# A change to a kernel

A Trainium2 kernel in Tile for eight cores. Each change is traced through the code before it is run; then its result is given, and at the end why.

## The inputs

From the reference program:

~~~python
D_MODEL = 1024
BATCH = 1
SEQ = 512
DEPTH = 2
HEAD_DIM = 64
ROT_DIM = HEAD_DIM // 4
ROPE_THETA = 500000.0
A_Q_HEADS = 8
A_KV_HEADS = 2
A_WINDOW = 128
B_GROUPS = ((128, 1), (512, 4), (2048, 16))
N_B_GROUPS = 3
B_HEADS_PER_GROUP = 4
D_FF = 4 * D_MODEL
PLE_DIM = 256
N_BRANCHES = 2
LN_EPS = 1e-5
DEEPNORM_ALPHA = (2 * DEPTH) ** 0.25
DEEPNORM_BETA = (8 * DEPTH) ** -0.25
A_Q_W = A_Q_HEADS * HEAD_DIM
A_KV_W = A_KV_HEADS * HEAD_DIM
B_HEADS = N_B_GROUPS * B_HEADS_PER_GROUP
B_W = B_HEADS * HEAD_DIM
B_OUT_W = B_HEADS_PER_GROUP * HEAD_DIM
GATE_W = N_BRANCHES * D_MODEL
D_IN = A_Q_W + 2 * A_KV_W + 3 * B_W + GATE_W
IN_SPLITS = (A_Q_W, A_Q_W + A_KV_W, A_Q_W + 2 * A_KV_W,
             A_Q_W + 2 * A_KV_W + B_W, A_Q_W + 2 * A_KV_W + 2 * B_W,
             A_Q_W + 2 * A_KV_W + 3 * B_W)
kernel_name = "hybrid_gated_window_dilated_encoder"
~~~

The reference program's inputs, by name, type and shape, before any split over the cores:

~~~text
x: bfloat16 [1, 512, 1024]
p: bfloat16 [2, 1, 512, 256]
w_in: bfloat16 [2, 1024, 5120]
b_gate: bfloat16 [2, 2048]
a_sink: bfloat16 [2, 8]
w_branch_a: bfloat16 [2, 512, 1024]
w_branch_b: bfloat16 [2, 256, 1024]
w_out: bfloat16 [2, 1024, 1024]
ln1_g: bfloat16 [2, 1024]
ln1_b: bfloat16 [2, 1024]
w_up: bfloat16 [2, 1024, 4096]
w_down: bfloat16 [2, 4096, 1024]
w_ple_gate: bfloat16 [2, 1024, 1024]
b_ple_gate: bfloat16 [2, 1024]
w_ple: bfloat16 [2, 256, 1024]
ln2_g: bfloat16 [2, 1024]
ln2_b: bfloat16 [2, 1024]
~~~

## The kernel

This version passes the check below.

~~~python
import numpy as np
import ml_dtypes
from concourse import mybir
import contextlib
import concourse.bass as bass
BF = mybir.dt.bfloat16
HF = mybir.dt.float16
F32 = mybir.dt.float32
I32 = mybir.dt.int32
AF = mybir.ActivationFunctionType
OP = mybir.AluOpType
AX = ("core_a", "core_b", "hbm")
G = [list(range(8))]
D, SEQ, HD = 1024, 512, 64
ALPHA = float((2 * 2) ** 0.25)
EPS = 1e-5
NEG = -1e30
CH = 256
NC = SEQ // CH
def input_shard_spec():
    return {
        "w_branch_a": (None, None, AX),
        "w_branch_b": (None, None, AX),
        "w_out": (None, None, AX),
        "w_up": (None, None, AX),
        "w_down": (None, AX, None),
        "w_ple_gate": (None, None, AX),
        "w_ple": (None, None, AX),
    }
def _bf(a):
    return np.ascontiguousarray(a).astype(ml_dtypes.bfloat16)
def _tables():
    pos = np.arange(SEQ, dtype=np.float32)
    inv = np.float32(500000.0) ** (-np.arange(0, 16, 2, dtype=np.float32) / np.float32(16))
    ang = pos[:, None] * inv[None, :]
    cos, sin = np.cos(ang), np.sin(ang)
    c = np.ones((HD, SEQ), np.float32)
    s = np.zeros((HD, SEQ), np.float32)
    c[0:8], c[8:16] = cos.T, cos.T
    s[0:8], s[8:16] = sin.T, sin.T
    c, s = np.concatenate([c, c]), np.concatenate([s, s])
    rope = np.stack([c, s], axis=1)
    ropep = np.stack([rope[:, :, p::2] for p in range(2)])
    rm = np.zeros((128, 128), np.float32)
    for h in (0, 64):
        for d in range(8):
            rm[h + d + 8, h + d] = -1.0
            rm[h + d, h + d + 8] = 1.0
    ident = np.eye(128, dtype=np.float32)
    i, j = np.arange(128)[:, None], np.arange(128)[None, :]
    ma = np.zeros((128, 3, 128), np.float32)
    ma[:, 0][j < i] = NEG
    ma[:, 2][j > i] = NEG
    mb = np.zeros((2, 128, 2, 768), np.float32)
    n = np.arange(512)[None, :]
    for p in range(2):
        for e in range(2):
            row = p + 2 * e + 4 * i
            mb[p, :, e, 0:512][np.abs(row - n) > 64] = NEG
            mb[p, :, e, 512:640][np.abs(i - j) > 64] = NEG
            mb[p, :, e, 640:768][(i - j) % 4 != 0] = NEG
    return rope, ropep, rm, ident, ma, mb
def kernel(tc, ins, outs):
    nc = tc.nc
    rope, ropep, rm, ident_np, ma, mb = _tables()
    psp = nc.sync.partition_id()
    pdv = nc.vector.partition_id()
    pgp = nc.gpsimd.partition_id()
    ppe = nc.tensor.partition_id()
    par_gp = pgp % 2
    par_dv = pdv % 2
    par_pe = ppe % 2
    E = mybir.EngineType
    es = contextlib.ExitStack()
    es2 = contextlib.ExitStack()
    with es:
        K1 = es.enter_context(tc.sbuf_pool(name="const", bufs=1))
        WP = es.enter_context(tc.sbuf_pool(name="wts", bufs=1))
        XB = es.enter_context(tc.sbuf_pool(name="xb", bufs=1))
        TP = es.enter_context(tc.sbuf_pool(name="tmp", bufs=2))
        PM = es.enter_context(tc.psum_pool(name="pm", bufs=3))
        PU = es.enter_context(tc.psum_pool(name="pu", bufs=3))
        PT = es.enter_context(tc.psum_pool(name="pt", bufs=2))
        def mm_ps(shape=(128, 512), dt=F32):
            return PM.tile(list(shape), dt, name="mm", tag="mm")
        def u_ps(shape=(128, 512), dt=F32):
            return PU.tile(list(shape), dt, name="up", tag="up")
        def t_ps(shape, dt=HF):
            return PT.tile(list(shape), dt, name="tr", tag="tr")
        cnt = [0]
        def evict(out, in_):
            cnt[0] += 1
            if cnt[0] % 2:
                nc.scalar.activation(out, in_, AF.Copy)
            else:
                nc.vector.tensor_copy(out, in_)
        PACE = {"n": 0, "q": []}
        def hold(load, ref):
            tc.add_manual_dep(load.ins, ref.ins.name, mybir.DependencyInfo(mybir.DependencyClass.Sync, mybir.DependencyReason.DATA),
                              reason="keeps the DMA queue short for the exchanges")
        def ld(out, in_):
            x = nc.sync.dma_start(out=out, in_=in_)
            if PACE["n"] and len(PACE["q"]) >= PACE["n"]:
                hold(x, PACE["q"][-PACE["n"]])
            PACE["q"].append(x)
            return x
        def const(arr, name, dt=HF, eng=None):
            t = K1.tile(list(arr.shape), dt, name=name)
            a = _bf(arr) if dt == BF else arr.astype(np.float16)
            (eng or nc.sync).dma_start(out=t[:], in_=nc.inline_tensor(a, name="c_" + name)[:])
            return t
        es.enter_context(tc.manual_schedule(engines={E.PE, E.DVE, E.Activation, E.Pool, E.SP}))
        xnat = [XB.tile([128, 2, D], BF, name=f"dn{c}") for c in range(2)]
        for t in range(4):
            ld(out=xnat[t // 2][:, t % 2, :], in_=ins["x"][0, t * 128:(t + 1) * 128, :])
            if t == 0:
                identb = const(ident_np, "identb", BF)
        W = [dict() for _ in range(2)]
        def wtile(l, name, shape):
            W[l][name] = WP.tile(list(shape), BF, name=name)
            return W[l][name]
        def load_qkv(l):
            wq = wtile(l, "wq", [128, 8, 768])
            src = ins["w_in"][l].rearrange("(k p) n -> p k n", p=128)
            q0, k0, v0 = 768, 768 + 768, 768 + 1536
            h64 = (psp // 2) * 64
            kv64 = (psp // 4) * 64
            cols = [512 + kv64, k0 + h64, psp * 64, q0 + h64, 640 + kv64, v0 + h64,
                    k0 + 256 + h64, k0 + 512 + h64, q0 + 256 + h64, q0 + 512 + h64,
                    v0 + 256 + h64, v0 + 512 + h64]
            for i, c in enumerate(cols):
                ld(out=wq[:, :, i * 64:(i + 1) * 64], in_=src[:, :, bass.ds(c, 64)])
        def load_gates(l):
            wg = wtile(l, "wg", [128, 8, 256])
            src = ins["w_in"][l].rearrange("(k p) n -> p k n", p=128)
            for i in range(2):
                ld(out=wg[:, :, i * 128:(i + 1) * 128], in_=src[:, :, bass.ds(3072 + 1024 * i + psp * 128, 128)])
        def load_ple(l):
            wpl = wtile(l, "wpl", [128, 2, 128])
            ld(out=wpl[:], in_=ins["w_ple"][l].rearrange("(k p) n -> p k n", p=128))
            pn = wtile(l, "pn", [128, 4, 256])
            ld(out=pn[:], in_=ins["p"][l, 0].rearrange("(t p) n -> p t n", p=128))
        def load_mix(l):
            wa = wtile(l, "wa", [64, 8, 128])
            ld(out=wa[:], in_=ins["w_branch_a"][l].rearrange("(r p) n -> p r n", p=64))
            wb = wtile(l, "wb", [128, 4, 128])
            ld(out=wb[64:128], in_=ins["w_branch_b"][l].rearrange("(r p) n -> p r n", p=64))
            wo = wtile(l, "wo", [128, 8, 128])
            ld(out=wo[:], in_=ins["w_out"][l].rearrange("(k p) n -> p k n", p=128))
        def load_up(l):
            wu = wtile(l, "wu", [128, 8, 512])
            s = ins["w_up"][l].rearrange("(k p) n -> p k n", p=128)
            for k in range(0, 8, 2):
                ld(out=wu[:, k:k + 2, :], in_=s[:, k:k + 2, :])
            wg = wtile(l, "wpg", [128, 8, 128])
            ld(out=wg[:], in_=ins["w_ple_gate"][l].rearrange("(k p) n -> p k n", p=128))
        def load_down(l):
            wd = wtile(l, "wd", [128, 4, D])
            s = ins["w_down"][l].rearrange("(k p) n -> p k n", p=128)
            for k in range(4):
                ld(out=wd[:, k, :], in_=s[:, k, :])
        load_qkv(0)
        rmt = const(rm, "rmt", eng=nc.gpsimd)
        ropet = const(rope, "ropet", eng=nc.gpsimd)
        ropept = K1.tile([128, 2, 256], HF, name="ropept")
        nc.gpsimd.dma_start(out=ropept[:], in_=nc.inline_tensor(ropep.astype(np.float16), name="c_ropep")[bass.ds(par_gp, 1)].squeeze(0))
        ident = const(ident_np, "ident", eng=nc.gpsimd)
        mat = const(ma, "mat", BF, eng=nc.gpsimd)
        sink = K1.tile([128, 2], BF, name="sink")
        nc.gpsimd.dma_start(out=sink[:], in_=ins["a_sink"][:, bass.ds(pgp, 1)].rearrange("l o -> o l").partition_broadcast(128).squeeze(1))
        pv = K1.tile([128, 128], BF, name="pv")
        nc.gpsimd.memset(pv[:], 0.0)
        PCI = {}
        r = 0
        for nm in ("ln1_g", "ln1_b", "ln2_g", "ln2_b", "b_ple_gate", "b_gate"):
            n = 32 if nm == "b_gate" else 16
            nc.gpsimd.dma_start(out=pv[r:r + n, :], in_=ins[nm].rearrange("l (k p) -> (l k) p", p=128))
            PCI[nm] = r
            r += n
        mbt = K1.tile([128, 2, 768], BF, name="mbt")
        ld(out=mbt[:], in_=nc.inline_tensor(_bf(mb), name="c_mb")[bass.ds(psp % 2, 1)].squeeze(0))
        load_gates(0)
        load_ple(0)
        load_mix(0)
        load_up(0)
        onesh = K1.tile([128, 1], HF, name="onesh")
        nc.vector.memset(onesh[:], 1.0 / D)
        onesb = K1.tile([128, 1], BF, name="onesb")
        nc.vector.memset(onesb[:], 1.0 / D)
        zts = K1.tile([128, 2, 128], HF, name="zts")
        nc.vector.memset(zts[:], 0.0)
        snda = XB.tile([64, SEQ], HF, name="snda")
        sndb = XB.tile([128, 256], HF, name="sndb")
        osa = XB.tile([128, 4, 64], HF, name="osa")
        osb = XB.tile([128, 2, 128], HF, name="osb")
        nc.gpsimd.memset(osb[:], 0.0)
        nsink = K1.tile([128, 2], F32, name="nsink")
        nc.gpsimd.tensor_scalar_mul(nsink[:], sink[:], -1.0)
        QZ = {}
        for nm, z0, n in (("qa", 64, 512), ("q0", 0, 256), ("qb1", 64, 256), ("qb2", 0, 256)):
            QZ[nm] = K1.tile([128, n], HF, name=nm)
            nc.gpsimd.memset(QZ[nm][z0:z0 + 64, :], 0.0)
        GB = {}
        for nm, l in (("ln1", 0), ("ln2", 0), ("ln1", 1)):
            GB[(nm, l)] = K1.tile([128, 8, 2], BF, name=f"gb{nm}{l}")
        czs = K1.tile([128, 8, 128], HF, name="czs")
        nc.gpsimd.memset(czs[:], 0.0)
        gbrow = K1.tile([128, D], BF, name="gbrow")
        nc.gpsimd.memset(gbrow[:], 0.0)
        XC = [XB.tile([128, 8, CH], HF, name=f"x_z1{c}") for c in range(NC)]
        for c in range(NC):
            for k0 in range(0, 8, 2):
                tp = (t_ps, mm_ps, u_ps)[(c * 4 + k0 // 2) % 3]((128, 2, CH), BF)
                for k in range(2):
                    for t in range(2):
                        nc.tensor.transpose(tp[:, k, t * 128:(t + 1) * 128], xnat[c][:, t, (k0 + k) * 128:(k0 + k + 1) * 128], identb[:])
                evict(XC[c][:, k0:k0 + 2, :], tp[:])
        ax = XB.tile([128, SEQ], F32, name="ax0")
        KC = {}
        def params():
            nc.gpsimd.dma_start(out=gbrow[0:1, :], in_=ins["ln2_g"][1:2, :])
            nc.gpsimd.dma_start(out=gbrow[32:33, :], in_=ins["ln2_b"][1:2, :])
            pcp = t_ps([128, 128], BF)
            nc.tensor.transpose(pcp[:], pv[:], identb[:])
            pc = KC["pc"] = K1.tile([128, 128], F32, name="pc")
            nc.vector.tensor_copy(pc[:], pcp[:])
            ow = KC["ow"] = K1.tile([128, 14], F32, name="ow")
            nc.vector.tensor_copy(ow[:], pc[:, 0:112].rearrange("p (a k) -> p a k", k=8)[:, :, bass.ds(pdv, 1)].squeeze(2))
            hb = KC["hb"] = K1.tile([128, 6], F32, name="hb")
            nc.vector.tensor_scalar_mul(hb[:], ow[:, 8:14], 0.5)
            hg1 = KC["hg1"] = K1.tile([128, 2], F32, name="hg1")
            nc.vector.tensor_scalar_mul(hg1[:], ow[:, 0:2], 0.5)
            ag = KC["ag"] = K1.tile([128, 8], F32, name="ag")
            nc.vector.tensor_scalar_mul(ag[:], ow[:, 0:8], ALPHA)
            for c in range(NC):
                nc.gpsimd.tensor_scalar_mul(ax[:, c * CH:(c + 1) * CH], XC[c][:, bass.ds(pgp, 1), :].squeeze(1), ALPHA)
            for key, t in GB.items():
                g0, bb0 = PCI[key[0] + "_g"] + 8 * key[1], PCI[key[0] + "_b"] + 8 * key[1]
                nc.gpsimd.tensor_copy(t[:, :, 0], pc[:, g0:g0 + 8])
                nc.gpsimd.tensor_copy(t[:, :, 1], pc[:, bb0:bb0 + 8])
        OWN = {"ln1_g": 0, "ln1_b": 2, "ln2_g": 4, "ln2_b": 6}
        def own(nm, l):
            i = OWN[nm] + l
            return KC["ow"][:, i:i + 1]
        def csb(key, parts):
            n = sum(p[2] for p in parts) // 128
            ps = mm_ps([128, n, 2])
            m = 0
            for out, w, cols in parts:
                for c0 in range(0, cols, 128):
                    for k in range(8):
                        nc.tensor.matmul(ps[:, m, :], w[:, k, c0:c0 + 128], GB[key][:, k, :], start=(k == 0), stop=(k == 7))
                    m += 1
            nc.scalar.activation(czs[:, 0:n, 0], ps[:, :, 0], AF.Copy)
            nc.vector.tensor_copy(czs[:, 0:n, 32], ps[:, :, 1])
            CS["n"] = n
            CS["parts"] = parts
        CS = {}
        def csb_t():
            tp = t_ps([128, CS["n"], 128])
            for m in range(CS["n"]):
                nc.tensor.transpose(tp[:, m, :], czs[:, m, :], ident[:])
            m = 0
            for out, w, cols in CS["parts"]:
                evict(out[:, 0:cols].rearrange("p (a b) -> p a b", b=128), tp[:, m:m + cols // 128, :])
                m += cols // 128
        CC = {}
        def xfer(name, dst, src, **kw):
            sem = CC["sems"].pop()
            inc = CC["cc"].remote_dma_broadcast_einops(dst, src, remote_sem=sem, **kw)
            CC["cc"].wait_inc(sem, inc, acquire=[dst])
        def gather(name, src):
            dst = CC["bufs"][name]
            xfer(name, dst[:] if name != "ob" else dst[64:128], src, repeat="R p f -> S p R f")
            return dst
        LN = {}
        T = CH // 128
        SQ = {}
        def stats_sq(c, y):
            ys = TP.tile([128, CH], BF, name="ys")
            nc.scalar.activation(ys[:], y, AF.Square)
            SQ[c] = (y, ys)
        def stats_pe(tag, c):
            y, ys = SQ[c]
            ps = t_ps([128, 2 * T], F32)
            for i, (s_, o_) in enumerate(((y, onesh), (ys[:], onesb))):
                for t in range(T):
                    nc.tensor.matmul(ps[:, i * T + t:i * T + t + 1], s_[:, t * 128:(t + 1) * 128], o_[:], start=True, stop=True)
            st = TP.tile([128, 2 * T], F32, name="st")
            nc.scalar.activation(st[:], ps[:], AF.Copy)
            gather(f"sg{tag}{c}", st[:])
        def stats_dve(tag, c):
            sg = CC["bufs"][f"sg{tag}{c}"]
            sm = TP.tile([128, 2 * T], F32, name="sm")
            nc.vector.reduce_sum(sm[:], sg[:].rearrange("p r f -> p f r"), axis=mybir.AxisListType.X)
            v = TP.tile([128, T], F32, name="v")
            t1 = TP.tile([128, T], F32, name="nt")
            w = TP.tile([128, T], F32, name="nw")
            vr = TP.tile([128, T], F32, name="nvr")
            r = TP.tile([128, T], F32, name="nr")
            rc = XB.tile([128, T], F32, name=f"rc{tag}{c}")
            rh = XB.tile([128, T], HF, name=f"rh{tag}{c}")
            nc.vector.scalar_tensor_tensor(t1[:], sm[:, 0:T], -1.0, sm[:, 0:T], OP.mult, OP.mult)
            nc.vector.tensor_scalar_mul(zts[:, :, 0], sm[:, 0:T], -1.0)
            nc.vector.tensor_add(v[:], t1[:], sm[:, T:])
            nc.vector.tensor_scalar(v[:], v[:], 0.0, EPS, OP.max, OP.add)
            nc.vector.tensor_scalar(r[:].bitcast(I32), v[:].bitcast(I32), -0.5, 1597463007.0, OP.mult, OP.add)
            nc.vector.tensor_mul(vr[:], v[:], r[:])
            nc.vector.tensor_mul(w[:], vr[:], r[:])
            nc.vector.tensor_scalar(t1[:], w[:], 0.37486049, -1.25083632, OP.mult, OP.add)
            nc.vector.tensor_mul(t1[:], t1[:], w[:])
            nc.vector.scalar_tensor_tensor(rh[:], t1[:], 1.87597716, r[:], OP.add, OP.mult)
            nc.vector.scalar_tensor_tensor(zts[:, :, 32], t1[:], 1.87597716, vr[:], OP.add, OP.mult)
            nc.vector.scalar_tensor_tensor(rc[:], t1[:], 1.87597716, r[:], OP.add, OP.mult)
            LN[(tag, c)] = (None, None, None, rc, rh)
        def stats_bc(tag, c):
            rc, rh = LN[(tag, c)][3:]
            ms = XB.tile([128, CH], HF, name=f"ms{tag}{c}")
            nmu = rstd = None
            if tag != "f":
                nmu = XB.tile([128, CH], F32, name=f"mu{tag}{c}")
                rstd = XB.tile([128, CH], F32, name=f"rstd{tag}{c}")
                pb = mm_ps([128, 2, CH])
                for t in range(T):
                    tl = slice(t * 128, (t + 1) * 128)
                    nc.tensor.matmul(pb[:, 1, tl], zts[:, t, 0:1].to_broadcast([128, 128]), ident[:], start=True, stop=True)
                for t in range(T):
                    tl = slice(t * 128, (t + 1) * 128)
                    nc.tensor.matmul(pb[:, 0, tl], rh[:, t:t + 1].to_broadcast([128, 128]), ident[:], start=True, stop=True)
            tp = t_ps([128, CH])
            for t in range(T):
                nc.tensor.transpose(tp[:, t * 128:(t + 1) * 128], zts[:, t, :], ident[:])
            nc.scalar.activation(ms[:], tp[:], AF.Copy)
            if tag != "f":
                nc.vector.tensor_copy(rstd[:], pb[:, 0, :])
                nc.scalar.activation(nmu[:], pb[:, 1, :], AF.Copy)
            LN[(tag, c)] = (nmu, rstd, ms, rc)
        def normed(out, y, ln, g, b):
            nmu, rstd, ms, rc = ln
            nc.gpsimd.tensor_add(out, y, nmu[:])
            nc.gpsimd.tensor_mul(out, out, rstd[:])
            nc.gpsimd.tensor_scalar(out, out, g, b, OP.mult, OP.add)
        axt = [ax, None]
        CSQ, CSG = None, None
        BUFS = {}
        class Layer:
            pass
        def open_layer(l):
            bufs = {}
            bufs["oa"] = XB.tile([64, 8, SEQ], HF, name="oa")
            bufs["ob"] = XB.tile([128, 8, 256], HF, name="ob")
            for c in range(NC):
                for nm in ("mx", "y"):
                    bufs[f"{nm}{c}"] = XB.tile([128, 8, CH], HF, name=f"x_{nm}{c}")
                bufs[f"r{c}"] = XB.tile([128, 8, CH], HF, name=f"x_r{c}")
                bufs[f"z{c}"] = XB.tile([128, 8, CH], HF, name=f"x_z{l}{c}")
                for t in ("a", "b" if l == 0 else "f"):
                    bufs[f"sg{t}{c}"] = XB.tile([128, 8, 2 * T], F32, name=f"sg{t}{c}")
            BUFS[l] = bufs
            CC["cc"] = es2.enter_context(tc.collective(replica_groups=G, shared_outs=[t[:] if n != "ob" else t[64:128] for n, t in bufs.items()], sems=14))
            CC["sems"] = list(CC["cc"].sems)
            CC["bufs"] = bufs
        QK = {}
        def qkv_tiles():
            QK["k1"] = XB.tile([128, SEQ], HF, name="k1")
            QK["k2"] = XB.tile([128, 256], HF, name="k2")
            QK["v1"] = XB.tile([128, 4, 128], HF, name="v1")
            QK["v2"] = XB.tile([128, 2, 128], HF, name="v2")
            QK["v2f"] = XB.tile([128, 256], HF, name="v2f")
        PR = {}
        def pgeo(g, c):
            nat = g < 3
            n = CH if nat else CH // 2
            os_ = slice(c * n, (c + 1) * n)
            pes = slice(0, CH) if nat else bass.ds(par_pe, 128, step=2)
            return nat, n, os_, pes
        def pmain(l, g, c):
            nat, n, os_, pes = pgeo(g, c)
            ps = PR["ps", g, c] = mm_ps()
            for k in range(8):
                KC["ref"] = nc.tensor.matmul(ps[:, 0:n], W[l]["wq"][:, k, g * 128:(g + 1) * 128], XC[c][:, k, pes],
                                             start=(k == 0), stop=(l == 0 and k == 7))
        def praw(l, g, c):
            nat, n, os_, pes = pgeo(g, c)
            ps = PR["ps", g, c]
            raw = PR["raw", g, c] = QK["v2f"][:, os_] if g == 5 else XB.tile([128, CH], HF, name=f"raw{(2 * g + c) % 4 if l == 0 else g % 3}")[:, 0:n]
            if l == 0:
                nc.scalar.activation(raw, ps[:, 0:n], AF.Copy)
            else:
                nmu, rstd, ms, rc = LN[("b", c)]
                nc.tensor.matmul(ps[:, 0:n], KC["csq"][:, g * 128:(g + 1) * 128], ms[:, pes], start=False, stop=True)
                if g == 2:
                    nc.scalar.activation(raw, ps[:, 0:n], AF.Copy)
                    return
                rs = rstd[:] if nat else rstd[:, bass.ds(par_dv, 128, step=2)]
                nc.vector.tensor_mul(raw, ps[:, 0:n], rs)
        def prope(l, g, c):
            nat, n, os_, pes = pgeo(g, c)
            raw = PR["raw", g, c]
            cs = slice(c * CH, (c + 1) * CH)
            if g == 2:
                tp = t_ps([128, 2, 128])
                for t in range(2):
                    nc.tensor.transpose(tp[:, t, :], raw[:, t * 128:(t + 1) * 128], ident[:])
                if l == 0:
                    nc.scalar.activation(QK["v1"][:, 2 * c:2 * c + 2, :], tp[:], AF.Copy)
                else:
                    for t in range(2):
                        nc.scalar.activation(QK["v1"][:, 2 * c + t, :], tp[:, t, :], AF.Copy, scale=LN[("b", c)][3][:, t:t + 1])
                return
            if g == 5:
                if c == NC - 1:
                    tp = t_ps([128, 2, 128])
                    for e in range(2):
                        nc.tensor.transpose(tp[:, e, :], QK["v2f"][:, e::2], ident[:])
                    nc.scalar.activation(QK["v2"][:], tp[:], AF.Copy)
                return
            pr = u_ps()
            nc.tensor.matmul(pr[:, 0:n], rmt[:], raw, start=True, stop=True)
            tab = ropet if nat else ropept
            t1 = TP.tile([128, CH], HF, name="t1")
            (nc.gpsimd if l else nc.vector).tensor_mul(t1[:, 0:n], raw, tab[:, 0, os_])
            t2 = TP.tile([128, CH], HF, name="t2")
            nc.vector.tensor_mul(t2[:, 0:n], pr[:, 0:n], tab[:, 1, os_])
            p2 = slice(c * 128, (c + 1) * 128)
            if g == 0:
                nc.vector.tensor_add(QK["k1"][:, cs], t1[:, 0:n], t2[:, 0:n])
            elif g == 1:
                nc.vector.tensor_add(QZ["qa"][0:64, cs], t1[0:64, 0:n], t2[0:64, 0:n])
                sl = bass.ds(par_dv, 128, step=2)
                nc.vector.tensor_add(QZ["q0"][64:128, p2], t1[64:128, sl], t2[64:128, sl])
            elif g == 3:
                nc.vector.tensor_add(QK["k2"][:, p2], t1[:, 0:n], t2[:, 0:n])
            else:
                nc.vector.tensor_add(QZ["qb1"][0:64, p2], t1[0:64, 0:n], t2[0:64, 0:n])
                nc.vector.tensor_add(QZ["qb2"][64:128, p2], t1[64:128, 0:n], t2[64:128, 0:n])
        GT = {}
        def gate(l, i, c):
            ps = mm_ps()
            for k in range(8):
                nc.tensor.matmul(ps[:, 0:CH], W[l]["wg"][:, k, i * 128:(i + 1) * 128], XC[c][:, k, :], start=(k == 0), stop=(l == 0 and k == 7))
            dst = GT["gt"][:, i, c * CH:(c + 1) * CH]
            b = KC["hb"][:, 2 + 2 * l + i:3 + 2 * l + i]
            if l == 0:
                nc.scalar.activation(dst, ps[:, 0:CH], AF.Tanh, bias=b, scale=0.5)
            else:
                nmu, rstd, ms, rc = LN[("b", c)]
                nc.tensor.matmul(ps[:, 0:CH], KC["csg"][:, i * 128:(i + 1) * 128], ms[:], start=False, stop=True)
                z = TP.tile([128, CH], F32, name="zg")
                nc.vector.tensor_mul(z[:], ps[:, 0:CH], rstd[:])
                nc.scalar.activation(dst, z[:], AF.Tanh, bias=b, scale=0.5)
        def ple_t(l, k):
            if k == 0:
                GT["pT"] = XB.tile([128, 2, SEQ], HF, name="pT")
            tp = t_ps([128, 512], BF)
            for t in range(4):
                nc.tensor.transpose(tp[:, t * 128:(t + 1) * 128], W[l]["pn"][:, t, k * 128:(k + 1) * 128], identb[:])
            evict(GT["pT"][:, k, :], tp[:])
        def ple_mm(l):
            plh = GT["plh"] = XB.tile([128, SEQ], F32, name="plh")
            ps = mm_ps()
            for k in range(2):
                nc.tensor.matmul(ps[:], W[l]["wpl"][:, k, :], GT["pT"][:, k, :], start=(k == 0), stop=(k == 1))
            nc.scalar.activation(plh[:], ps[:], AF.Copy, scale=0.5)
        AT = {}
        def S_a(l, t):
            lo, hi = max(0, t - 1), min(4, t + 2)
            n = (hi - lo) * 128
            sp = u_ps()
            nc.tensor.matmul(sp[:, 0:n], QZ["qa"][:, t * 128:(t + 1) * 128], QK["k1"][:, lo * 128:hi * 128], start=True, stop=True)
            ss = XB.tile([128, 386], F32, name=f"ss{t}")
            nm = TP.tile([128, 1], F32, name="nm")
            mk = mat[:, lo - t + 1:hi - t + 1, :].rearrange("p a b -> p (a b)")
            nc.gpsimd.tensor_copy(ss[:, n:n + 1], nsink[:, l:l + 1])
            nc.vector.tensor_tensor_reduce(ss[:, 0:n], sp[:, 0:n], mk, -0.125, nsink[:, l:l + 1], OP.add, OP.min, nm[:])
            p_ = XB.tile([128, 386], HF, name=f"pa{t}")
            if t == 0:
                AT["dena"] = XB.tile([128, 4], F32, name="dena")
            nc.scalar.activation(p_[:, 0:n + 1], ss[:, 0:n + 1], AF.Exp, bias=nm[:], scale=-1.0, accum_out=AT["dena"][:, t:t + 1])
            AT["a", t] = (p_, lo, hi)
        def T_a(t, act=False):
            p_, lo, hi = AT["a", t]
            n = (hi - lo) * 128
            tp = t_ps([128, 384])
            for j in range(hi - lo):
                nc.tensor.transpose(tp[:, j * 128:(j + 1) * 128], p_[:, j * 128:(j + 1) * 128], ident[:])
            pt = XB.tile([128, 384], HF, name=f"pta{t}")
            if act:
                nc.scalar.activation(pt[:, 0:n], tp[:, 0:n], AF.Copy)
            else:
                nc.vector.tensor_copy(pt[:, 0:n], tp[:, 0:n])
            AT["pa", t] = pt
        def V_a(t):
            p_, lo, hi = AT["a", t]
            pt = AT["pa", t]
            op = AT["oa", t] = mm_ps([128, 64])
            for j in range(hi - lo):
                nc.tensor.matmul(op[:], pt[:, j * 128:(j + 1) * 128], QK["v1"][:, lo + j, 0:64], start=(j == 0), stop=(j == hi - lo - 1))
            den = AT["dena"][:, t:t + 1]
            nc.vector.reciprocal(den, den)
            nc.scalar.activation(osa[:, t, :], op[:], AF.Copy, scale=den)
        def O_a():
            tp = t_ps([64, 512])
            for t in range(4):
                nc.tensor.transpose(tp[:, t * 128:(t + 1) * 128], osa[:, t, :], ident[:])
            nc.scalar.activation(snda[:], tp[:], AF.Copy)
            gather("oa", snda[:])
        def O_b():
            tp = t_ps([128, 256])
            for e in range(2):
                nc.tensor.transpose(tp[:, e * 128:(e + 1) * 128], osb[:, e, :], ident[:])
            nc.vector.tensor_copy(sndb[64:128, :], tp[64:128, :])
            gather("ob", sndb[64:128, :])
        def S_b(e):
            cl = slice(e, 256, 2)
            sp = u_ps()
            nc.tensor.matmul(sp[:], QZ["q0"][:, cl], QK["k1"][:], start=True, stop=True)
            sp2 = mm_ps()
            nc.tensor.matmul(sp2[:, 0:128], QZ["qb1"][:, cl], QK["k2"][:, cl], start=True, stop=True)
            nc.tensor.matmul(sp2[:, 128:256], QZ["qb2"][:, cl], QK["k2"][:, cl], start=True, stop=True)
            ss = TP.tile([128, 768], F32, name="ssb")
            nm = TP.tile([128, 2], F32, name="nmb")
            nc.vector.tensor_tensor_reduce(ss[:, 0:512], sp[:], mbt[:, e, 0:512], -0.125, 3e38, OP.add, OP.min, nm[:, 0:1])
            nc.vector.tensor_tensor_reduce(ss[:, 512:768], sp2[:, 0:256], mbt[:, e, 512:768], -0.125, nm[:, 0:1], OP.add, OP.min, nm[:, 1:2])
            p_ = TP.tile([128, 768], HF, name="pb")
            den = TP.tile([128, 1], F32, name="denb")
            nc.scalar.activation(p_[:], ss[:], AF.Exp, bias=nm[:, 1:2], scale=-1.0, accum_out=den[:, 0:1])
            AT["b", e] = (p_, den)
        def T_b(e):
            p_, den = AT["b", e]
            tp = t_ps([128, 768])
            for j in range(6):
                nc.tensor.transpose(tp[:, j * 128:(j + 1) * 128], p_[:, j * 128:(j + 1) * 128], ident[:])
            pt = TP.tile([128, 768], HF, name="ptb")
            nc.vector.reciprocal(den[:, 0:1], den[:, 0:1])
            nc.vector.tensor_copy(pt[:], tp[:])
            AT["pb", e] = pt
        def V_b(e):
            p_, den = AT["b", e]
            pt = AT["pb", e]
            op = mm_ps([128, 64])
            for j in range(6):
                v = QK["v1"][:, j, 64:128] if j < 4 else QK["v2"][:, e, (j - 4) * 64:(j - 3) * 64]
                nc.tensor.matmul(op[:], pt[:, j * 128:(j + 1) * 128], v, start=(j == 0), stop=(j == 5))
            nc.scalar.activation(osb[:, e, 64:128], op[:], AF.Copy, scale=den[:, 0:1])
        MA = {}
        def mix_a(l, c):
            pa = u_ps()[:, 0:CH]
            for R in range(8):
                nc.tensor.matmul(pa, W[l]["wa"][:, R, :], CC["bufs"]["oa"][:, R, c * CH:(c + 1) * CH], start=(R == 0), stop=(R == 7))
            m1 = MA[c] = XB.tile([128, CH], F32, name=f"m1{c}")
            nc.vector.scalar_tensor_tensor(m1[:], GT["gt"][:, 0, c * CH:(c + 1) * CH], 1.0, pa, OP.add, OP.mult)
        def mix_b(l, c):
            pb = mm_ps()
            pbv = pb[:, 0:CH].rearrange("m (i e q) -> m q e i", e=2, q=2)
            for q in range(2):
                for h in range(4):
                    R = 2 * h + q
                    rhs = CC["bufs"]["ob"][64:128, R, :].rearrange("p (e i) -> p e i", e=2)[:, :, c * 64:(c + 1) * 64]
                    nc.tensor.matmul(pbv[:, q], W[l]["wb"][64:128, h, :], rhs, start=(h == 0), stop=(h == 3))
            m2 = TP.tile([128, CH], F32, name="m2")
            nc.vector.scalar_tensor_tensor(m2[:], GT["gt"][:, 1, c * CH:(c + 1) * CH], 1.0, pb[:, 0:CH], OP.add, OP.mult)
            mx = XB.tile([128, CH], HF, name=f"mx{c}")
            nc.vector.tensor_add(mx[:], MA[c][:], m2[:])
            gather(f"mx{c}", mx[:])
        Y, AXG = {}, {}
        def make_axg(l, c):
            if c == 0:
                AXG[l] = XB.tile([128, SEQ], F32, name="axg")
            cs = slice(c * CH, (c + 1) * CH)
            nc.gpsimd.tensor_scalar_mul(AXG[l][:, cs], axt[l][:, cs], own("ln1_g", l))
        WO = {}
        def wout_main(l, c):
            cs = slice(c * CH, (c + 1) * CH)
            M = CC["bufs"][f"mx{c}"]
            ps = WO[c] = mm_ps()
            for k in range(8):
                nc.tensor.matmul(ps[:, 0:CH], W[l]["wo"][:, k, :], M[:, k, :], start=(k == 0), stop=(k == 7))
        def wout_fin(l, c):
            cs = slice(c * CH, (c + 1) * CH)
            ps = WO[c]
            yg = XB.tile([128, CH], HF, name=f"yg{c}")
            nc.vector.scalar_tensor_tensor(yg[:], ps[:, 0:CH], KC["hg1"][:, l:l + 1], AXG[l][:, cs], OP.mult, OP.add)
            gather(f"y{c}", yg[:])
            y = Y[c] = XB.tile([128, CH], HF, name=f"y{c}")
            nc.vector.scalar_tensor_tensor(y[:], ps[:, 0:CH], 0.5, axt[l][:, cs], OP.mult, OP.add)
            stats_sq(c, y[:])
        UP, U, PG = {}, {}, {}
        def up_main(l, c, j):
            ps = UP[c, j] = u_ps()
            X = CC["bufs"][f"y{c}"]
            for i in range(2):
                f = 2 * j + i
                for k in range(8):
                    KC["ref"] = nc.tensor.matmul(ps[:, i * CH:(i + 1) * CH], W[l]["wu"][:, k, f * 128:(f + 1) * 128], X[:, k, :], start=(i == 0 and k == 0), stop=False)
        def up_fin(l, c):
            nmu, rstd, ms, rc = LN[("a", c)]
            u = U[c] = XB.tile([128, 4, CH], HF, name=f"u{c}")
            for j in range(2):
                ps = UP[c, j]
                for i in range(2):
                    f = 2 * j + i
                    nc.tensor.matmul(ps[:, i * CH:(i + 1) * CH], KC["csu"][:, f * 128:(f + 1) * 128], ms[:], start=False, stop=(i == 1))
                rr = TP.tile([128, 2, CH], HF, name="rr")
                nc.vector.scalar_tensor_tensor(rr[:], ps[:].rearrange("p (a b) -> p a b", a=2), 0.0,
                                               rstd[:].unsqueeze(1).to_broadcast([128, 2, CH]), OP.max, OP.mult)
                nc.scalar.activation(u[:, 2 * j:2 * j + 2, :], rr[:], AF.Square)
        def pg_main(l, c):
            ps = PG[c] = mm_ps()
            X = CC["bufs"][f"y{c}"]
            for k in range(8):
                nc.tensor.matmul(ps[:, 0:CH], W[l]["wpg"][:, k, :], X[:, k, :], start=(k == 0), stop=False)
        def pg_fin(l, c):
            nmu, rstd, ms, rc = LN[("a", c)]
            ps = PG[c]
            nc.tensor.matmul(ps[:, 0:CH], KC["csp"][:], ms[:], start=False, stop=True)
            z = TP.tile([128, CH], F32, name="zp")
            nc.vector.tensor_mul(z[:], ps[:, 0:CH], rstd[:])
            th = PG["th", c] = XB.tile([128, CH], F32, name=f"th{c}")
            nc.scalar.activation(th[:], z[:], AF.Tanh, bias=KC["hb"][:, l:l + 1], scale=0.5)
        REST, RESTG = {}, {}
        def rest_a(l, c):
            cs = slice(c * CH, (c + 1) * CH)
            if c == 0:
                REST[l] = XB.tile([128, SEQ], F32, name="rest")
                RESTG[l] = XB.tile([128, SEQ], F32, name="restg")
            normed(REST[l][:, cs], Y[c][:], LN[("a", c)], KC["ag"][:, l:l + 1], KC["ag"][:, 2 + l:3 + l])
        def rest_b(l, c):
            cs = slice(c * CH, (c + 1) * CH)
            r = REST[l][:, cs]
            th = PG["th", c]
            nc.vector.scalar_tensor_tensor(th[:], th[:], 1.0, GT["plh"][:, cs], OP.add, OP.mult)
            nc.gpsimd.tensor_add(r, r, th[:])
            nc.gpsimd.tensor_scalar_mul(RESTG[l][:, cs], r, own("ln2_g", l))
        def down_g(l, c):
            dn = XB.tile([128, 8, CH], HF, name=f"dn{c}")
            for S in range(0, 8, 2):
                ps = mm_ps()
                for i in range(2):
                    for f in range(4):
                        nc.tensor.matmul(ps[:, i * CH:(i + 1) * CH], W[l]["wd"][:, f, (S + i) * 128:(S + i + 1) * 128], U[c][:, f, :], start=(f == 0), stop=(f == 3))
                evict(dn[:, S:S + 2, :].rearrange("p a b -> p (a b)"), ps[:])
                if S < 6:
                    yield
            rv = CC["bufs"][f"r{c}"]
            xfer(f"r{c}", rv[:], dn[:], rearrange="R p S f -> S p R f")
            yield
        Z = {}
        def red(l, c):
            cs = slice(c * CH, (c + 1) * CH)
            rv = CC["bufs"][f"r{c}"]
            ps = mm_ps()
            for R in range(8):
                nc.tensor.matmul(ps[:, 0:CH], ident[:], rv[:, R, :], start=(R == 0), stop=(R == 7))
            zg = XB.tile([128, CH], HF, name=f"zg{c}")
            nc.vector.scalar_tensor_tensor(zg[:], ps[:, 0:CH], own("ln2_g", l), RESTG[l][:, cs], OP.mult, OP.add)
            gather(f"z{c}", zg[:])
            z = Z[c] = XB.tile([128, CH], HF, name=f"z{c}")
            nc.vector.tensor_add(z[:], ps[:, 0:CH], REST[l][:, cs])
            stats_sq(c, z[:])
        OT = {}
        def out_main(c, t):
            X = CC["bufs"][f"z{c}"]
            for h in range(2):
                ps = OT[c, t, h] = (mm_ps, u_ps)[t]()
                for k in range(4):
                    nc.tensor.matmul(ps[:, k * 128:(k + 1) * 128], X[:, 4 * h + k, t * 128:(t + 1) * 128], ident[:], start=(k == 0), stop=False)
        def out_fin(c, t):
            nmu, rstd, ms, rc = LN[("f", c)]
            if t == 0:
                OT["o", c] = XB.tile([128, 2, D], BF, name=f"dn{c}")
            ot = OT["o", c][:, t, :]
            for h in range(2):
                ps = OT[c, t, h]
                nc.tensor.matmul(ps[:], ms[:, t * 128:(t + 1) * 128], gbrow[:, h * 512:(h + 1) * 512], start=False, stop=True)
                o = ot[:, h * 512:(h + 1) * 512]
                if h == 0:
                    nc.scalar.activation(o, ps[:], AF.Copy, scale=rc[:, t:t + 1])
                else:
                    nc.vector.tensor_scalar_mul(o, ps[:], rc[:, t:t + 1])
            r0 = c * CH + t * 128
            nc.sync.dma_start(out=outs[0][0, r0:r0 + 128, :], in_=ot)
        KC["csq"] = K1.tile([128, 768], HF, name="csq")
        KC["csg"] = K1.tile([128, 256], HF, name="csg")
        KC["csu"] = K1.tile([128, 512], HF, name="csu")
        KC["csp"] = K1.tile([128, 128], HF, name="csp")
        def run(g, n=99):
            for _ in range(n):
                if next(g, "end") == "end":
                    return
        open_layer(0)
        qkv_tiles()
        seq = [(g, c) for g in range(6) for c in range(NC)]
        extra = {5: lambda: S_a(0, 0), 6: lambda: S_a(0, 1), 7: lambda: (S_a(0, 2), T_a(0)), 8: lambda: (S_a(0, 3), T_a(1)),
                 9: lambda: (V_a(0), T_a(2)), 10: lambda: (V_a(1), prope(0, 4, 1)), 11: lambda: (S_b(0), T_a(3), S_b(1), V_a(2))}
        for i, (g, c) in enumerate(seq):
            pmain(0, g, c)
            praw(0, g, c)
            if 2 <= i < 11:
                prope(0, *seq[i - 2])
            if i == 7:
                params()
            if i in extra:
                extra[i]()
        GT["gt"] = XB.tile([128, 2, SEQ], HF, name="gt")
        for l in range(2):
            first = l == 0
            last = l == 1
            csu = lambda: csb(("ln1", l), ((KC["csu"], W[l]["wu"], 512), (KC["csp"], W[l]["wpg"], 128)))
            csq = lambda: csb(("ln2", 0), ((KC["csq"], W[1]["wq"], 768), (KC["csg"], W[1]["wg"], 256)))
            if first:
                prope(0, 5, 1); V_a(3)
                gate(0, 0, 0); T_b(0); O_a(); T_b(1); gate(0, 1, 0); V_b(0); V_b(1)
                gate(0, 0, 1)
            else:
                gate(1, 0, 1); V_b(0); V_b(1)
            O_b()
            make_axg(l, 0); make_axg(l, 1)
            mix_a(l, 0)
            mix_a(l, 1)
            gate(l, 1, 1)
            mix_b(l, 0)
            mix_b(l, 1)
            csu()
            ple_t(l, 0); ple_t(l, 1)
            csb_t()
            wout_main(l, 0)
            wout_fin(l, 0)
            wout_main(l, 1)
            stats_pe("a", 0)
            wout_fin(l, 1)
            ple_mm(l)
            stats_pe("a", 1)
            up_main(l, 0, 0)
            if first:
                load_down(0)
                hold(PACE["q"][-4], KC["ref"])
                load_qkv(1)
                load_gates(1)
                PACE["n"] = 2
                load_ple(1)
                load_mix(1)
            up_main(l, 0, 1)
            stats_dve("a", 0)
            stats_bc("a", 0)
            rest_a(l, 0)
            pg_main(l, 0)
            up_fin(l, 0)
            pg_fin(l, 0)
            rest_b(l, 0)
            up_main(l, 1, 0)
            run(down_g(l, 0))
            stats_dve("a", 1)
            up_main(l, 1, 1)
            stats_bc("a", 1)
            rest_a(l, 1)
            pg_main(l, 1)
            up_fin(l, 1)
            pg_fin(l, 1)
            if first:
                load_up(1)
                csq()
            tb = "f" if last else "b"
            red(l, 0)
            if first:
                csb_t()
            d1 = down_g(l, 1)
            run(d1, 1)
            stats_pe(tb, 0)
            rest_b(l, 1)
            run(d1)
            if first:
                XC = [CC["bufs"][f"z{c}"] for c in range(NC)]
                qkv_tiles()
                axt[1] = XB.tile([128, SEQ], F32, name="ax0")
                GT["gt"] = XB.tile([128, 2, SEQ], HF, name="gt")
                load_down(1)
                stats_dve("b", 0)
                pmain(1, 0, 0); pmain(1, 1, 0)
                stats_bc("b", 0)
                praw(1, 0, 0); praw(1, 1, 0)
                pmain(1, 2, 0); prope(1, 0, 0)
                red(l, 1)
                praw(1, 2, 0); prope(1, 1, 0)
                pmain(1, 3, 0); prope(1, 2, 0)
                stats_pe("b", 1)
                praw(1, 3, 0)
                pmain(1, 4, 0); prope(1, 3, 0); praw(1, 4, 0)
                pmain(1, 5, 0); prope(1, 4, 0); praw(1, 5, 0)
                stats_dve("b", 1)
                S_a(1, 0)
                gate(1, 0, 0); gate(1, 1, 0)
                T_a(0, True)
                es2.close()
                pmain(1, 0, 1); V_a(0); pmain(1, 1, 1)
                stats_bc("b", 1)
                open_layer(1)
                praw(1, 0, 1); praw(1, 1, 1)
                pmain(1, 3, 1); prope(1, 0, 1); prope(1, 1, 1); praw(1, 3, 1)
                pmain(1, 4, 1); S_a(1, 1); S_a(1, 2); prope(1, 3, 1); praw(1, 4, 1)
                pmain(1, 2, 1); S_a(1, 3); prope(1, 4, 1); T_a(1, True); praw(1, 2, 1)
                S_b(0); S_b(1)
                pmain(1, 5, 1); prope(1, 2, 1); T_a(2); praw(1, 5, 1)
                V_a(1); T_a(3); T_b(0); V_a(2); V_a(3); T_b(1); prope(1, 5, 1); O_a()
                normed(axt[1][:, 0:CH], Z[0][:], LN[("b", 0)], KC["ag"][:, 4:5], KC["ag"][:, 6:7])
                normed(axt[1][:, CH:], Z[1][:], LN[("b", 1)], KC["ag"][:, 4:5], KC["ag"][:, 6:7])
            else:
                stats_dve("f", 0)
                out_main(0, 0); out_main(0, 1)
                stats_bc("f", 0)
                out_fin(0, 0); out_fin(0, 1)
                red(l, 1)
                stats_pe("f", 1)
                stats_dve("f", 1)
                out_main(1, 0); out_main(1, 1)
                stats_bc("f", 1)
                out_fin(1, 0); out_fin(1, 1)
                es2.close()
~~~

## The check

Each version is built for the chip and then run in the instruction-level simulator with its race detector on. The run must end, and the outputs must be finite and agree with the reference within bounds. A version can fail by a data race, a semaphore race, a deadlock, NaN or inf, wrong values, a read of memory that it has not written, or a refusal by the build. The simulator fills memory that was never written with NaN and refuses most reads of bytes that still belong to an earlier tile. Tile gives a tile its slot at its first write; tiles of one tag take their slots in the order in which the code first writes them, while other ready work may be reordered; a deadlock over slots is found when the kernel is built.

## Change 1, to the kernel above

~~~diff
--- before.py
+++ after.py
@@ -758,7 +758,6 @@
             up_fin(l, 1)
             pg_fin(l, 1)
             if first:
-                load_up(1)
                 csq()
             tb = "f" if last else "b"
             red(l, 0)
@@ -774,34 +773,37 @@
                 qkv_tiles()
                 axt[1] = XB.tile([128, SEQ], F32, name="ax0")
                 GT["gt"] = XB.tile([128, 2, SEQ], HF, name="gt")
-                load_down(1)
                 stats_dve("b", 0)
                 pmain(1, 0, 0); pmain(1, 1, 0)
                 stats_bc("b", 0)
-                praw(1, 0, 0); praw(1, 1, 0)
-                pmain(1, 2, 0); prope(1, 0, 0)
+                pmain(1, 2, 0)
+                praw(1, 0, 0); praw(1, 1, 0); praw(1, 2, 0)
                 red(l, 1)
-                praw(1, 2, 0); prope(1, 1, 0)
-                pmain(1, 3, 0); prope(1, 2, 0)
+                prope(1, 0, 0); pmain(1, 3, 0); prope(1, 1, 0)
                 stats_pe("b", 1)
-                praw(1, 3, 0)
-                pmain(1, 4, 0); prope(1, 3, 0); praw(1, 4, 0)
-                pmain(1, 5, 0); prope(1, 4, 0); praw(1, 5, 0)
+                praw(1, 3, 0); pmain(1, 4, 0); prope(1, 2, 0); praw(1, 4, 0)
+                pmain(1, 5, 0); prope(1, 3, 0); praw(1, 5, 0)
+                gate(1, 0, 0)
+                prope(1, 4, 0); S_a(1, 0)
                 stats_dve("b", 1)
-                S_a(1, 0)
-                gate(1, 0, 0); gate(1, 1, 0)
+                gate(1, 1, 0)
+                es2.close()
+                pmain(1, 0, 1)
+                load_up(1)
+                hold(PACE["q"][-5], KC["ref"])
+                load_down(1)
+                pmain(1, 1, 1)
                 T_a(0, True)
-                es2.close()
-                pmain(1, 0, 1); V_a(0); pmain(1, 1, 1)
                 stats_bc("b", 1)
                 open_layer(1)
-                praw(1, 0, 1); praw(1, 1, 1)
-                pmain(1, 3, 1); prope(1, 0, 1); prope(1, 1, 1); praw(1, 3, 1)
-                pmain(1, 4, 1); S_a(1, 1); S_a(1, 2); prope(1, 3, 1); praw(1, 4, 1)
-                pmain(1, 2, 1); S_a(1, 3); prope(1, 4, 1); T_a(1, True); praw(1, 2, 1)
-                S_b(0); S_b(1)
-                pmain(1, 5, 1); prope(1, 2, 1); T_a(2); praw(1, 5, 1)
-                V_a(1); T_a(3); T_b(0); V_a(2); V_a(3); T_b(1); prope(1, 5, 1); O_a()
+                pmain(1, 2, 1)
+                praw(1, 0, 1); V_a(0); praw(1, 1, 1); praw(1, 2, 1)
+                pmain(1, 3, 1); prope(1, 0, 1); praw(1, 3, 1); prope(1, 1, 1)
+                pmain(1, 4, 1); prope(1, 2, 1); prope(1, 3, 1); praw(1, 4, 1)
+                pmain(1, 5, 1); S_a(1, 1); prope(1, 4, 1); praw(1, 5, 1)
+                S_a(1, 2)
+                S_b(0); S_b(1); T_a(1); S_a(1, 3); prope(1, 5, 1)
+                T_a(2); V_a(1); T_b(0); V_a(2); T_a(3); T_b(1); V_a(3); O_a()
                 normed(axt[1][:, 0:CH], Z[0][:], LN[("b", 0)], KC["ag"][:, 4:5], KC["ag"][:, 6:7])
                 normed(axt[1][:, CH:], Z[1][:], LN[("b", 1)], KC["ag"][:, 4:5], KC["ag"][:, 6:7])
             else:
~~~

### Trace

1. The diff, in order.
   - `load_up(1)` leaves the spot before `csq()`; it touches tags `wu` and `wpg` and the SP queue.
   - `load_down(1)` leaves the spot before `stats_dve("b", 0)`; it touches tag `wd`.
   - Layer-1 half 0 is reordered: `pmain(1,2,0)` goes ahead of all `praw`, three `praw` run together, and the `prope` calls come later. This touches `mm` (3 PSUM banks), `up`, `tr` and `raw0..raw2`.
   - `gate(1,0,0)` and `S_a(1,0)` precede `stats_dve("b", 1)`; `gate(1,1,0)` follows it.
   - `es2.close()` precedes `T_a(0, True)`. Both loads come after `pmain(1,0,1)`, with `hold(PACE["q"][-5], KC["ref"])`.
   - Half 1 is reordered: `pmain(1,2,1)` goes before the `praw` calls, `V_a(0)` later, and `S_a`/`S_b`/`T_*`/`V_a` are reshuffled. `T_a(1)` loses `act`.

2. Weights. Does anything read `W[1]["wu"]` before the moved load? `csq` uses `W[1]["wq"]` and `W[1]["wg"]`, filled by `load_qkv(1)` and `load_gates(1)`. The first readers of layer-1 `wu`, `wpg` and `wd` are `csu()`, `up_main(1,...)`, `pg_main(1,...)` and `down_g(1,...)`, all in the second trip of the loop. The earlier owners of those slots are last read by `up_main(0,1,1)`, `pg_main(0,1)` and `down_g(0,1)`, all traced earlier. Every write follows the old reads and precedes the new ones.

3. The hold index. `load_up` appends four `wu` pieces (k = 0, 2, 4, 6) and one `wpg`, five entries, so `[-5]` is the first `wu` piece. `KC["ref"]` was last set by `pmain(1,0,1)` at k = 7. Can this close a cycle? That matmul needs `wq`, `z1` and a free `mm` bank; none needs the new loads. `PACE["n"]` is 2, so each load also waits on the load two before it, and load 1's predecessors were issued long before. The edges all point backwards in the trace.

4. `mm` banks in half 0, 3 slots. `pmain(1,0,0)` takes A, `pmain(1,1,0)` takes B, and `pb` of `stats_bc("b", 0)` takes C. `pmain(1,2,0)` is a fourth tile, first written while A and B wait for `praw`. If slots rotated strictly, it would need A, whose release needs `nc.tensor.matmul(... KC["csq"] ...)`, later on the same PE queue: a deadlock. Is rotation strict? The version before the change settles it. There `pmain(1,0,1)`, `V_a(0)`, `pmain(1,1,1)` and then `pb` of `stats_bc("b", 1)` are four consecutive `mm` tiles. The first is live until `praw(1,0,1)`, traced after `pb`. That order builds only if `pb` takes the slot `V_a(0)` freed, so a freed slot is taken out of turn. C is freed by `nc.vector.tensor_copy(rstd[:], pb[:, 0, :])` and the `nmu` copy, both before `pmain(1,2,0)`. It takes C.

5. The rest of `mm`. The three `praw` empty A, B and C, each by an evacuation that does not need a later bank. `red(l, 1)` then takes one and releases it by `nc.vector.tensor_add(z[:], ...)`. `pmain` 3, 4 and 5 each end in their `praw` before more than one other tile opens, and the two gates are each emptied at once.
   - Half 1: `pmain(1,0,1)` A, `pmain(1,1,1)` B, `pb` C and freed, `pmain(1,2,1)` C, `praw(1,0,1)` frees A, `V_a(0)` takes A and frees it by its `osa` write.
   - `S_b` and later `V_a` hold one bank briefly. No moment needs four.

6. Open accumulation. Does a `start=True` elsewhere clear a pending `pmain` group? The Trainium skill's PSUM page says that a first matmul clears bits over its whole bank and quadrants. Each open group here is a separate padded bank, and the tile in between (`pb`) is in another. The closing `csq` matmul adds to an untouched bank.

7. `raw` tags, one slot each, layer 1 named `raw{g % 3}`: g 0 and 3 share `raw0`, 1 and 4 share `raw1`, g 2 has `raw2`.
   - `praw(1,3,0)` follows `prope(1,0,0)`; `praw(1,4,0)` follows `prope(1,1,0)`.
   - `praw(1,0,1)` follows `prope(1,3,0)`; `praw(1,1,1)` follows `prope(1,4,0)`; `praw(1,2,1)` follows `prope(1,2,0)`.
   - `praw(1,3,1)` follows `prope(1,0,1)`; `praw(1,4,1)` follows `prope(1,1,1)`.
   Every reuse comes after its reader.

8. Attention inputs.
   - `S_a(1,0)` reads `k1` 0:256 and `qa` 0:128, written by `prope` (1,0,0) and (1,1,0).
   - `S_a(1,1)` reads `k1` 0:384, after `prope(1,0,1)`; `S_a(1,2)` and `S_a(1,3)` need `qa` of half 1, after `prope(1,1,1)`.
   - `S_b` needs `q0`, `qb1`, `qb2` and `k2`; `prope(1,3,1)` and `prope(1,4,1)` precede it.
   - `V_a(0)` reads `v1` tiles 0 and 1 from `prope(1,2,0)` and `pta0` from `T_a(0)`; `V_a(1)` needs `v1` tile 2, after `prope(1,2,1)`.
   - `T_a(1)`, `T_a(2)`, `T_a(3)` each follow their `S_a` and precede their `V_a`. `V_b` reads `v2` after `prope(1,5,1)`, and `v2f` holds both halves by then. `prope(1,5,0)` would do nothing.
   `T_a(1)` on VectorE is a PSUM read into SBUF, legal by the same PSUM page.

9. Statistics. `stats_dve("b", 1)` rewrites `zts`; `stats_bc("b", 0)` read it earlier, and `stats_bc("b", 1)` comes next. `gate(1,1,0)` uses `LN[("b", 0)]`, whose tiles carry suffix `b0`, so the second half does not disturb it.

10. The collective. Is any layer-0 exchange still unissued at the new `es2.close()`? The 14 semaphores serve oa, ob, mx×2, y×2, sga×2, r×2, z×2 and sgb×2. The last are z1 in `red(l, 1)` and sgb1 in `stats_pe("b", 1)`, both earlier, each with `wait_inc`. Reads of z1 after the close existed before too, and the `x_z1` tags belong to the initial input tiles. `open_layer(1)` still follows every reader of `x_r1` and sgb1.

11. `tr` and `up`: in the reordered stretch each tile is emptied within its own call (`prope`, `S_a`, `S_b`, `T_a`, `T_b`, the stats), so two and three slots suffice there. `TP` tags with two slots (`nm`, `ssb`, `pb`, `ptb`, `denb`) see at most two live.

12. Weighing. The riskiest new access is the write of `pmain(1,2,0)` into a fourth `mm` tile while two are pending; the `rstd` and `nmu` copies in `stats_bc` free a bank before it. The hold edge points backwards, and all producers precede their readers. No fault is found; the forecast is a pass, the remaining doubt lying in slot choice.

Verdict before the run: it passes the check (chance of passing: 87 in 100).

### Result

The version passed the check.

## Why change 1 passed

A near version deadlocked:

~~~text
concourse.bass_interp.DeadlockException: Deadlock detected!
Tile mm_1612 (needed by I-1613, InstMatmult from kernel.py::498) is waiting for a slot of tag 'mm' (without tag= or offset=, a tile's tag is its name) of pool 'pm' (bufs=3); all of that tag's slots are held by mm_1538, mm_1559, mm_1603.
If the tiles on a line above must be live at the same time, raise bufs= for their tag or give some of them another tag.
Core 0, ins I-1614, InstMatmult from kernel.py::498 deadlocked waiting for instruction I-1613, InstMatmult from kernel.py::498 to start in instruction I-1614
[cut]
~~~

From that version to this one:

~~~diff
--- before.py
+++ after.py
@@ -797,6 +797,6 @@
                 stats_bc("b", 1)
                 open_layer(1)
-                pmain(1, 2, 1); V_a(0)
-                praw(1, 0, 1); praw(1, 1, 1); praw(1, 2, 1)
+                pmain(1, 2, 1)
+                praw(1, 0, 1); V_a(0); praw(1, 1, 1); praw(1, 2, 1)
                 pmain(1, 3, 1); prope(1, 0, 1); praw(1, 3, 1); prope(1, 1, 1)
                 pmain(1, 4, 1); prope(1, 2, 1); prope(1, 3, 1); praw(1, 4, 1)
~~~

The change moves `pmain(1, 2, 1)` ahead of the half-1 `praw` calls, so three accumulations are open in tag `mm`, whose pool `pm` has `bufs=3`. `pmain(1, 0, 1)` and `pmain(1, 1, 1)` hold two slots. `pb` of `stats_bc("b", 1)` uses the third and frees it through the copies into `rstd` and `nmu`, and `pmain(1, 2, 1)` takes that one. `V_a(0)` then needs a fourth slot for `op`.

The line that keeps this right is `praw(1, 0, 1); V_a(0); praw(1, 1, 1); praw(1, 2, 1)`: the first `praw` closes its sum with the `KC["csq"]` matmul, its `tensor_mul` into `raw` empties the bank, and `V_a(0)` takes it.

In the near version `pmain(1, 2, 1); V_a(0)` stood before every half-1 `praw`. The message names `mm_1612` waiting for a slot held by `mm_1538`, `mm_1559` and `mm_1603`: the `op` of `V_a(0)` and the three `pmain` tiles. Line 498, counted back from `up_fin(l, 1)` at line 758 in the diff of change 1, is the matmul of `V_a`; I-1613 and I-1614 are its two matmuls, j = 0 and 1. The `praw` matmuls whose evacuations would free a bank stand later in the same PE order, so nothing could move.

The deciding rule is in the message: a tile waits while all slots of its tag are held. `bufs=3` comes from the code.

On a chip. No chip run of this version is shown, and a pass in the simulator leaves that open.

The trace in hindsight. The forecast was right. Step 5 decided it: `praw(1,0,1)` "frees A, `V_a(0)` takes A". The near version's deadlock shows that, with the three half-1 `pmain` tiles open, a `praw` has to come before `V_a(0)`. Step 4's reasoning about `pb` and `pmain(1,2,0)` holds as well, although step 12 ranked that place as riskiest, while the near version broke at `V_a(0)`. The pass settles the doubt over slot choice and the question whether the hold closes a cycle. No step rested on left-out lines.

To carry over. When a reordering opens several PSUM accumulations before their evacuations, count the live tiles of the tag at each new tile's first write, and check that the matmul whose evacuation frees a slot comes earlier in the PE order.
